# A change to a kernel

A Trainium2 kernel in Tile. Each change is traced through the code before it is run; then its result is given, and at the end why.

## The inputs

From the reference program:

~~~python
D_MODEL = 1024
BATCH = 1
SEQ = 1024
DEPTH = 2
GRID_W = 64
CTX_LEN = 256
N_EVEN = (DEPTH + 1) // 2
N_ODD = DEPTH // 2
EPS = 1e-6
RWKV_HEAD = 64
RWKV_HEADS = (3 * D_MODEL // 4) // RWKV_HEAD
RWKV_W = RWKV_HEADS * RWKV_HEAD
LORA_W = 64
LORA_A = 64
FOUR_GROUPS = 4
FOUR_W = D_MODEL - RWKV_W
FOUR_GROUP_W = FOUR_W // FOUR_GROUPS
MIX_W = RWKV_W + FOUR_W
N_SHIFT = 3 * RWKV_W + 2 * LORA_W + 2 * LORA_A
EVEN_IN = N_SHIFT + RWKV_W + 2 * FOUR_W
RWKV_GN_EPS = 64e-5
RET_HEADS = 8
RET_HEAD = D_MODEL // RET_HEADS
RET_W = RET_HEADS * RET_HEAD
ODD_IN = 4 * RET_W
RET_CHUNK = 128
ROPE_BASE = 10000.0
kernel_name = "hybrid_rwkv7_fnet_retention_dit"
_drawn_inputs = setup_inputs
def setup_inputs(seed: int = 0) -> dict:
    key = jax.random.key(seed)
    ks = jax.random.split(key, 24)
    f32 = jnp.float32
    nrm = lambda k, shape, s: jax.random.normal(k, shape, f32) * s
    D = D_MODEL
    gam = 1.0 - 2.0 ** (-5.0 - jnp.arange(RET_HEADS, dtype=f32))
    return {
        'x': nrm(ks[0], (BATCH, SEQ, D), 1.0),
        'c': nrm(ks[1], (BATCH, D), 1.0),
        'ctx': nrm(ks[2], (BATCH, CTX_LEN, D), 1.0),
        'c_ctx': nrm(ks[3], (D,), 1.0),
        'ada_w': nrm(ks[4], (DEPTH, D, 3 * D), D ** -0.5),
        'ada_b': nrm(ks[5], (DEPTH, 3 * D), 0.02),
        'norm_pre': 1.0 + nrm(ks[6], (DEPTH, D), 0.05),
        'norm_post': 1.0 + nrm(ks[7], (DEPTH, D), 0.05),
        'ev_w_in': nrm(ks[8], (N_EVEN, D, EVEN_IN), D ** -0.5),
        'ev_mu': jax.random.uniform(ks[9], (N_EVEN, N_SHIFT), f32),
        'ev_w0': jax.random.uniform(ks[10], (N_EVEN, 2, RWKV_W), f32, -4.0, 0.5),
        'ev_w2': nrm(ks[11], (N_EVEN, 2, LORA_W, RWKV_W), 0.1 * LORA_W ** -0.5),
        'ev_a0': nrm(ks[12], (N_EVEN, 2, RWKV_W), 0.5),
        'ev_a2': nrm(ks[13], (N_EVEN, 2, LORA_A, RWKV_W), 0.1 * LORA_A ** -0.5),
        'ev_k_k': 0.85 + nrm(ks[14], (N_EVEN, RWKV_W), 0.05),
        'ev_k_a': 1.0 + nrm(ks[15], (N_EVEN, RWKV_W), 0.05),
        'ev_r_k': nrm(ks[16], (N_EVEN, RWKV_HEADS, RWKV_HEAD), 0.1),
        'ev_lnx_g': 1.0 + nrm(ks[17], (N_EVEN, RWKV_W), 0.05),
        'ev_lnx_b': nrm(ks[18], (N_EVEN, RWKV_W), 0.02),
        'ev_w_out': nrm(ks[19], (N_EVEN, MIX_W, D), MIX_W ** -0.5),
        'od_w_in': nrm(ks[20], (N_ODD, D, ODD_IN), D ** -0.5),
        'od_decay_logit': (jnp.log(gam) - jnp.log1p(-gam)) + nrm(ks[21], (N_ODD, 2, RET_HEADS), 0.1),
        'od_w_out': nrm(ks[22], (N_ODD, RET_W, D), RET_W ** -0.5),
    }
def setup_inputs(seed=0):
    import zlib
    import numpy as np
    out = dict(_drawn_inputs(seed))
    spreads = {}
    factors = {'ev_w2': 4.58, 'ev_lnx_b': 4.288}
    for name, (base, spread) in spreads.items():
        noise = np.random.default_rng([zlib.crc32(name.encode()), seed]).standard_normal(out[name].shape)
        drawn = base * np.exp(spread * noise) if base else spread * noise
        out[name] = __import__('jax').numpy.asarray(drawn.astype(out[name].dtype))
    for name, factor in factors.items():
        out[name] = (out[name] * factor).astype(out[name].dtype)
    return out
~~~

## The kernel

This version passes the check below. Parts that the changes do not touch are left out, as marked.

~~~python
import math
from contextlib import ExitStack
import numpy as np
import concourse.bacc as bacc
import concourse.bass as bass
import concourse.tile as tile
from concourse import mybir
from concourse.bass_utils import run_bass_kernel_spmd
F32 = mybir.dt.float32
F32R = mybir.dt.float32r
AF = mybir.ActivationFunctionType
ALU = mybir.AluOpType
AX = mybir.AxisListType
PSUM = bass.MemoryType.PSUM
DRAM = bass.MemoryType.DRAM
CDEC = math.exp(-0.5)
T = 1280
BL = [(0, 256), (256, 512), (768, 512)]
EW = 3
NQ = 0
# ... lines 21 to 37 stand in the diff
KF2 = 5
RPL = {2:"l1",3:"b4 t",4:"l1",5:"T l1",6:"S l2",7:"l1 k4"}
AP = ()
KP = ()
VPL = {0:"B",2:"l2",3:"l2",4:"l2 q o0",5:"u",6:"o1 p"}
LPL = {0:"o0",1:"u",2:"o1 p",6:"b4"}
# ... lines 44 to 58 stand in the diff
TT = 1
TS = 7
RW = (2,1,1,1)
def host_consts():
    f = np.float32
    c = {}
    t = np.arange(128)
    c["ident"] = np.eye(128)
    same = (t[:, None] // 64) == (t[None, :] // 64)
    s = np.arange(64)
    a = s[:, None] < s[None, :]
    r = s[:, None] <= s[None, :]
# ... lines 71 to 79 left out
    c["mscan"] = np.broadcast_to((np.arange(384) % 64 != 0)[None], (128, 384))
# ... lines 81 to 104 left out
    inv = f(10000.0) ** (-np.arange(0, 64, 2, dtype=f) / f(64))
    ang = (rc[:, :, None] * inv.astype(f)).reshape(1024, 64).T.astype(np.float64)
# ... lines 107 to 110 left out
    c["xpos"] = np.broadcast_to(np.stack([t + 1, 128 - t], 0)[None], (128, 2, 128))
    c["zpos"] = np.concatenate([np.broadcast_to(127 - t[:, None], (128, 8)), np.broadcast_to(t[:, None], (128, 8))], 1)
# ... lines 113 to 148 left out
def pieces(d, p0, n):
# ... lines 150 to 153 left out
    if p0 < 256:
        m = min(n, 256 - p0)
        out.append((0, m, 256 - p0 - m))
    if m < n:
        out.append((m, n - m, 1536 - p0 - n))
# ... lines 159 to 168 left out
def load_consts(g, names, pool):
    nc = g.nc
    for n in names:
        ap = g.I[n]
        t = pool.tile(list(ap.shape), F32, name=n)
        nc.sync.dma_start(t, ap)
        g.K[n] = t
def setup(g, es):
    nc, tc = g.nc, g.tc
    cp = es.enter_context(tc.tile_pool(name="cp", bufs=1, reuse_waits="tile"))
    g.cp = cp
    es.enter_context(tc.manual_schedule())
# ... lines 181 to 193 left out
def derived(g):
# ... lines 195 to 197 left out
    def sl(n):
        nonlocal o
# ... lines 200 to 216 left out
    nc.vector.tensor_tensor(out=muc, in0=g.col("mu").unsqueeze(1).broadcast_to([128, 6, 20]),
                            in1=g.K["cls"].unsqueeze(2).broadcast_to([128, 6, 20]), op=ALU.mult)
# ... lines 219 to 233 left out
class LateAda:
    def __init__(self, g, pool):
        self.g, self.pool, self.todo, self.ld = g, pool, list(range(16)), []
        ada_sides(g, pool)
    def load(self, s, buf):
        n = self.todo.pop(0)
        self.g.nc.sync.dma_start(buf, self.g.I["ada_w"][1].rearrange("(k p) f -> p k f", p=128)[:, :, 128 * n : 128 * n + 128])
        self.ld.append((s, n, buf))
# ... lines 242 to 245 left out
        for f, (_, _, aw) in enumerate(ld):
# ... lines 247 to 260 left out
        for nm, src in (("adbb", g.I["ada_b"][l : l + 1, 2048 + f0 : 2048 + f0 + 256]), ("adnb", g.I["npost"][l : l + 1, f0 : f0 + 256])):
# ... lines 262 to 268 left out
    pa = pp.tile([128, 512], F32, tag="gen", name=f"pada{l}_{n}")
# ... lines 270 to 275 left out
def ada_columns(g, l, at, ap, pc):
# ... lines 277 to 282 left out
    dst = (g.shc, g.scc)[which][:, l, k0 : k0 + n, :]
# ... lines 284 to 287 left out
def ada_second(g, ld, ap, sp, pp):
    nc = g.nc
    mm = nc.tensor.matmul
    l, n = ld[:2]
    if n < 8:
        ada_columns(g, l, (n // 4, 2 * (n % 4)), ap, pp.tile([128, 512], F32, tag="gen", name=f"padc{l}_{n}"))
# ... lines 294 to 297 left out
            pg = pp.tile([128, 512], F32, tag="gen", name=f"padg{l}_{n}_{s}")
# ... lines 299 to 310 left out
        pt = pp.tile([128, 512], F32, tag="gen", name=f"ptr{name}_{k}")
# ... lines 312 to 316 left out
def split_T(g, pts, c0, l, s, hh, hl, sp):
    nc = g.nc
    for k in range(0, 8, 2):
# ... lines 320 to 325 left out
        eng = nc.gpsimd if k % 4 else nc.vector
        eng.tensor_tensor(out=ld, in0=hv, in1=hd.bitcast(F32), op=ALU.subtract)
class Ada:
    def __init__(self, g, es):
        self.g = g
        self.wp = es.enter_context(g.tc.tile_pool(name="awp", bufs=1, reuse_waits="tile"))
        self.sp = es.enter_context(g.tc.tile_pool(name="sp0", bufs=1, reuse_waits="tile"))
# ... lines 333 to 339 left out
        for _ in range(n):
# ... lines 341 to 345 left out
def front(g, A, load, split, steps):
    nc, tc = g.nc, g.tc
    hh, hl = g.hh, g.hl
    with ExitStack() as es:
        xp = es.enter_context(tc.tile_pool(name="xp", bufs=1, reuse_waits="tile"))
# ... lines 351 to 391 left out
        def modulate(i):
# ... lines 393 to 397 left out
            for k in (2 * i, 2 * i + 1):
                eng = nc.gpsimd if k % 2 == 0 else nc.vector
# ... lines 400 to 450 left out
        for i, (st, mv) in enumerate(((wh, g.hh), (wh, g.hl), (wl, g.hh))):
# ... lines 452 to 477 left out
def gate_tile(g, ps, ft):
    nc = g.nc
    pc, pl = ps
    dst = g.D["G"][6 + ft - 28] if ft >= 28 else g.D["G"][ft - 20]
# ... lines 482 to 494 left out
        for i, (st, mv) in enumerate(((wh, g.hh), (wh, g.hl), (wl, g.hh))):
# ... lines 496 to 519 left out
def fourier(g, i, fT):
    nc, fp, K = g.nc, g.fp, g.K
    mm, vt, gt_ = nc.tensor.matmul, nc.vector.tensor_tensor, nc.gpsimd
# ... lines 523 to 549 left out
        pt = g.gen.tile([128, 512], F32, tag="gen", name=f"pf{nm}")
        for j, (src, m) in enumerate(parts):
# ... lines 552 to 565 left out
    pt = g.gen.tile([128, 512], F32, tag="gen", name=f"pfc{i}")
# ... lines 567 to 571 left out
        pt = g.gen.tile([128, 512], F32, tag="gen", name=f"pfl{i}_{par}")
# ... lines 573 to 579 left out
class Pair:
# ... lines 581 to 610 left out
    def norm(self):
        g, p, nc = self.g, self.p, self.g.nc
        pn = g.gen.tile([128, 512], F32, tag="gen", name=f"pn{p}")
        for j in range(10):
            nc.tensor.matmul(pn[:, 2 * j : 2 * j + 2], lhsT=self.sq[:, 128 * j : 128 * j + 128], rhs=g.K["selh"], start=True, stop=True)
        self.rn = g.sm.tile([128, 20], F32, tag="rn", name=f"rn{p}")
        nc.vector.tensor_scalar(out=self.rn, in0=pn[:, :20], scalar1=1e-24, scalar2=None, op0=ALU.max)
        nc.gpsimd.tensor_tensor(out=self.rn, in0=self.rn, in1=g.K["mhalf"].broadcast_to([128, 20]), op=ALU.pow)
    def values(self):
# ... lines 620 to 622 left out
            pv = g.gen.tile([128, 512], F32, tag="gen", name=f"pvt{p}_{t0}")
# ... lines 624 to 627 left out
        for e in range(2):
            src = vt[64 * e : 64 * e + 64]
            dst = g.D["VT"][p // 2].rearrange("t (s e) x f -> e t s x f", e=2)
# ... lines 631 to 641 left out
        for src, w, wh, dst, bias in ((g.WL[d], g.LW["w2"], self.wh[0], sgd, g.w0h), (g.AL[d], g.LW["a2"], self.wh[1], thd, g.a0h)):
            for b0, bn in BL:
                pa = g.gen.tile([128, 512], F32, tag="gen", name=f"pa{p}_{d}_{b0}")
# ... lines 645 to 652 left out
        pb = g.gen.tile([128, 512], F32, tag="gen", name=f"pb{p}")
# ... lines 654 to 657 left out
    def spread(self):
        g, p, nc = self.g, self.p, self.g.nc
        self.kk = g.pt.tile([128, T], F32, tag="kk", name=f"kk{p}")
        src = g.D["RN"][p].rearrange("(j h) t -> h j t", h=2)
# ... lines 662 to 665 left out
        for b0, bn in BL:
# ... lines 667 to 678 left out
    def operands(self, d, hf):
# ... lines 680 to 708 left out
        nc.sync.dma_start(g.D["AR"][p // 2][:, 10 * hf : 10 * hf + 10, 2 * d + p % 2], ar)
        nc.sync.dma_start(g.D["BK"][p // 2][:, 10 * hf : 10 * hf + 10, 2 * d + p % 2], bk)
# ... lines 711 to 717 left out
    def bonus(self):
        g, p, nc, v = self.g, self.p, self.g.nc, self.v
        for b0, bn in BL:
            pb = g.gen.tile([128, 512], F32, tag="gen", name=f"pbo{p}_{b0}")
            u = self.kd[0][:, b0 : b0 + bn]
            nc.tensor.matmul(pb[:, :bn], lhsT=g.K["onesbd"], rhs=u, start=True, stop=True)
            nc.vector.tensor_tensor(out=u, in0=pb[:, :bn], in1=v[:, b0 : b0 + bn], op=ALU.mult)
            yield
        (nc.gpsimd if p == g.npair - 1 else nc.sync).dma_start(g.D["Y0"][p], self.kd[0])
def phaseA(g, B=None):
    nc, tc = g.nc, g.tc
    es, el, ep = ExitStack(), ExitStack(), ExitStack()
    hp = es.enter_context(tc.tile_pool(name="hp", side="right", bufs=1, reuse_waits="tile"))
    g.hh = hp.tile([128, 8, T], F32R, name="hh")
    g.hl = hp.tile([128, 8, T], F32R, name="hl")
    g.wp = es.enter_context(tc.tile_pool(name="wp", side="right", bufs=3, reuse_waits="tile"))
# ... lines 734 to 743 left out
    def split(j):
        if j < len(halves):
            i, h = halves[j]
            wts.setdefault(i, {})[h] = w_split(g, seq[i], h, raw.pop((i, h)))
    g.gen = ep.enter_context(tc.tile_pool(name="gna", bufs=2, space=PSUM, reuse_waits="tile"))
    g.pg = ep.enter_context(tc.tile_pool(name="pg", bufs=2, space=PSUM, reuse_waits="tile"))
    at = [2]
# ... lines 751 to 756 left out
    def gemm(plan={}):
        i = at[0]
        at[0] += 1
        out, steps = product(i)
        for k in range(8):
            if k % 4 == 0:
                ahead(2 * i + 2 + k // 4)
            next(steps)
            for f in plan.get(k, ()):
                f()
        return out
    def some(gen, n):
        def f():
            for _ in range(n):
                next(gen, 0)
# ... lines 772 to 816 left out
    g.sm = e1.enter_context(tc.tile_pool(name="smA", bufs=2, reuse_waits="tile"))
# ... lines 818 to 824 left out
    next(F0)
    F1 = fourier(g, 1, fourier_in(g, f1, 1))
    next(F1)
# ... lines 828 to 833 left out
    for p in range(g.npair + 1):
# ... lines 835 to 841 left out
        if not old:
            P.wsplit()
            P.square()
            P.norm()
            pr = gemm({0: [lambda: P.take(2, v)], 1: [some(lo0, 2)], 2: [some(lo0, 2)], 3: [some(lo0, 2)], KT: [P.turned, some(lo1, 2)], KF: [P.spread, some(lo1, 2)], 6: [some(lo1, 2)], 7: [some(keys, 4)]})
        elif P:
# ... lines 848 to 850 left out
            P.norm()
# ... lines 852 to 868 left out
    next(B, 0)
    g.mp = e1.enter_context(tc.tile_pool(name="mpG", bufs=GB, reuse_waits="tile"))
    g.pg = e1.enter_context(tc.tile_pool(name="pgG", bufs=4, space=PSUM, reuse_waits="tile"))
    for i in range(at[0], len(seq)):
        ahead(2 * i + 2)
        for k in gate_blocks(g, seq[i], wts[i]):
            if k == 3:
                ahead(2 * i + 3)
            next(B, 0)
    e1.close()
    es.close()
def phaseB(g):
    nc, tc = g.nc, g.tc
    mm = nc.tensor.matmul
    es, et = ExitStack(), ExitStack()
    K = g.K
    tail = Ctx()
    g.tail = tail
# ... lines 887 to 894 stand in the diff
    NG = g.npair // 2
# ... lines 896 to 901 stand in the diff
    ps2 = es.enter_context(tc.tile_pool(name="psc", side="right", bufs=1, space=PSUM, reuse_waits="tile"))
    PSC = ps2.tile([128, 2, 512], F32, name="psc")
    dr = es.enter_context(tc.tile_pool(name="drl", bufs=2, space=DRAM))
    ZS, Y2P, BKP, SCR, ARR = [], [], [], [], []
    def slots(pool, n0, n1, a0, a1, z):
        for i in range(a0, a1):
            ARR.append(pool.tile([128, 4, 128], F32, name=f"arr{i}"))
        for i in range(n0, n1):
            SCR.append(pool.tile([128, 4, 2, 128], F32, name=f"scr{i}"))
        for i in z:
            ZS.append(pool.tile([128, 4, 4, 64], F32, name=f"zs{i}"))
            nc.gpsimd.memset(ZS[i], 0.0)
    def inverse_of(s):
        return ZS[s // 4 % 3][:, s % 4]
    tail.consts = lambda: load_consts(g, ["cenbd"], tail.tp)
    for i in range(NB):
# ... lines 918 to 923 stand in the diff
    def gtile(name):
        return tail.gen.tile([128, 512], F32, tag="gen", name=name)
    def load_ops(s):
        if 0 <= s < NS:
            AR[s] = ARR[s % (L + 3)]
            nc.sync.dma_start(AR[s], g.D["AR"][s // 20][:, s % 20])
            BK[s] = BKP[s % NB]
            nc.sync.dma_start(BK[s], g.D["BK"][s // 20][:, s % 20])
    def load_v(k):
        if k < NS // 2:
            VU[k] = st.rp.tile([128, 2, 4, 2, 64], F32, tag="vu", name=f"vu{k}", bufs=2)
            if k % 10 == 0:
                nc.gpsimd.memset(VU[k][0:64, 0], 0.0)
            (nc.scalar if VQ else nc.sync).dma_start(VU[k][64:128].rearrange("p c x h v -> p c x (h v)"), g.D["VT"][k // 10][:, 2 * k % 20 : 2 * k % 20 + 2])
    def load_y(gi, b0):
        Y[gi, b0] = st.pd.tile([128, 2, 256], F32, tag="y", name=f"y{gi}_{b0}", bufs=NY)
        for q in range(2):
            nc.sync.dma_start(Y[gi, b0][:, q], g.D["Y0"][2 * gi + q][:, b0 : b0 + 256])
    def load_group(gi):
        if 0 <= gi < NG:
            PCS[gi] = st.sm.tile([128, 2, 2, 20], F32, tag="pc", name=f"pc{gi}")
            for q in range(2):
                nc.sync.dma_start(PCS[gi][:, :, q], g.D["PC"][2 * gi + q])
            if gi:
                load_y(gi, 0)
    def steps(m):
        return min(8, NS - 8 * m)
    def scores(s):
        for x in range(4):
            for h in range(2):
                for m in range(2):
                    mm(PSC[H[m], h, 128 * x : 128 * x + 128], lhsT=BK[s][H[h], x, H[m]], rhs=AR[s][H[h], x, :], start=True, stop=True, tile_position=(64 * h, 64 * m))
    def masked(s):
        sc = SC[s] = SCR[s % (L + 1)]
        for d in range(2):
# ... lines 959 to 967 stand in the diff
            nc.scalar.dma_start(BR[s], g.D["BK"][s // 20][:, s % 20])
    def arow(s):
        if 0 <= s < NS:
            for h in range(2):
                nc.scalar.copy(SC[s][0:64, :, h, 0:64], AR[s][H[h], :, 0:64])
    def tok(s):
        if 0 <= s < NS:
            BT[s] = st.rp.tile([128, 4, 128], F32, tag="bt", name=f"bt{s}", bufs=NT)
            pt = gtile(f"pt{s}")
            br = BR.pop(s)
# ... lines 978 to 995 stand in the diff
            n, k = 31 - s, s + 1
            tv = tp[:, : k * n].rearrange("p (a b) -> p a b", b=n)
            eng.tensor_tensor(out=tv, in0=ZZ[:, 0:k, s : s + 1].broadcast_to([U, k, n]), in1=TL[:, s : s + 1, s + 1 : 32].broadcast_to([U, k, n]), op=ALU.mult)
            zo = ZZ[:, 0:k, s + 1 : 32]
            eng.tensor_tensor(out=zo, in0=zo, in1=tv, op=ALU.add)
            if s < 30:
# ... lines 1002 to 1012 stand in the diff
        for c in range(4):
            nc.sync.dma_start(SC[4 * q + c][0:32, :, :, 0:32].rearrange("t x h s -> t (x h) s"), DX[32 * i + 8 * c : 32 * i + 8 * c + 8].rearrange("u t s -> t u s"))
        for b in range(2):
            for h in range(2):
                src = DZ[n * b + 32 * i : n * b + 32 * i + 32].rearrange("(i h) s t -> h s i t", h=2)[h]
                dst = ZS[q % 3][64 * h + 32 * b : 64 * h + 32 * b + 32, :, :, 32 * b : 32 * b + 32].rearrange("p c x t -> p (c x) t")
                nc.sync.dma_start(dst, src)
    def offd1(s):
# ... lines 1021 to 1027 stand in the diff
    def offd1_out(s):
        if not 0 <= s < NS:
# ... lines 1030 to 1050 stand in the diff
        for q in range(2):
            nc.sync.dma_start(cg[:, 2 + q], g.D["G"][2 * gi + q][:, bs])
        pc = gtile("pcen" + nm)
# ... lines 1054 to 1134 stand in the diff
        rows(ER[st.tick % len(ER)])
        yield
    rp = st.rp = es.enter_context(tc.tile_pool(name="rp", side="right", bufs=1, reuse_waits="tile"))
    slots(rp, E, L + 1, E + EA, L + 3, range(EZ, 3))
    st.pd = es.enter_context(tc.tile_pool(name="pd", bufs=2, reuse_waits="tile"))
    cq = es.enter_context(tc.tile_pool(name="cq", bufs=1, reuse_waits="tile"))
    sm = st.sm = es.enter_context(tc.tile_pool(name="sm", bufs=2, reuse_waits="tile"))
    late_ada = LateAda(g, cq)
    for i in range(2):
        Y2P.append(cq.tile([128, 2, 4, 64], F32, name=f"y2p{i}"))
        nc.gpsimd.memset(Y2P[i], 0.0)
    tail.gen = tail.eg.enter_context(tc.tile_pool(name="gen", bufs=2, space=PSUM, reuse_waits="tile"))
# ... lines 1147 to 1154 stand in the diff
        for j in AL.get(s, ()):
            late_ada.load(s, SCR[j % (L + 1)].rearrange("p x h t -> p (x h) t"))
    def late_sum(s):
# ... lines 1158 to 1169 stand in the diff
                continue
            if i != 4:
                buf = SCR[[j for j in range(NS - L - 1, NS) if j % (L + 1) >= E][min(i, 4)] % (L + 1)].rearrange("p x h t -> p (x h) t")
            else:
                buf = ZS[(NS // 4 - 2) % 3].rearrange("p c x t -> p (c x t)").rearrange("p (k t) -> p k t", t=128)
            if i in (2, 3):
                tail.pre[0][i - 2] = buf
                nc.sync.dma_start(buf, g.D["YT"][:, :, 128 * (i - 2) : 128 * (i - 1)].rearrange("k p t -> p k t"))
            else:
                k = len(tail.pre[1])
                tail.pre[1][k] = buf.rearrange("p k t -> p (k t)")
                nc.sync.dma_start(tail.pre[1][k], g.I["w_eo"][128 * k : 128 * k + 128, :])
    def fetch(s):
        nonlocal nl
        while nl <= ns + NB - 1 and nl < max(s, 0) + L + 3:
            load_ops(nl)
            nl += 1
    def scored():
        nonlocal ns
# ... lines 1189 to 1196 stand in the diff
            scores(ns)
# ... lines 1198 to 1204 stand in the diff
        rows(RW[i % 4])
    rows_until(0)
    offd1(0)
    offd1_out(0)
    tok(0)
    offd2(0)
    offd2_out(0)
    arow(0)
    load_late(1)
    for s in range(NS):
        gi, c = divmod(s, 20)
        st.s = s
        if c == 16:
            load_group(gi + 1)
        for b0 in {2: (256, 1024), 6: (512, 768)}.get(c, ()):
            load_y(gi, b0)
        ar, sc, vu, z = AR[s], SC[s], VU[s // 2][:, s % 2], inverse_of(s)
        pc = PCS[gi].rearrange("p d q c -> p (d q) c")[:, :, c : c + 1]
        rows_until(s + 1)
# ... lines 1224 to 1230 stand in the diff
        offd1_out(s + 1)
        if c % 2 == 0:
            PY = pw.tile([128, 4, 2, 64], F32, tag="py", name=f"pyo{s}", bufs=2)
        for x in range(4 if c else 0):
            for h in range(2):
                mm(PY[H[h], x, c % 2], lhsT=STS[s % 2][H[h], x], rhs=ar[H[h], x, 64:128], start=x == 0, stop=False, tile_position=(64 * h, 64 * h))
        for x in range(4):
# ... lines 1238 to 1257 stand in the diff
                tt(out=VU[(s + 1) // 2][0:64, (s + 1) % 2, :, h], in0=inc[H[h]], in1=pc[H[h]].broadcast_to([64, 4, 64]), op=ALU.mult)
            tt(out=STS[1 - s % 2], in0=inc, in1=pc.broadcast_to([128, 4, 64]), op=ALU.mult)
        if ahead:
            scored()
        fetch(s)
        slot(2)
        for x in range(4):
            for h in range(2):
                mm(PY[H[h], x, c % 2], lhsT=vu[:, x, h], rhs=sc[:, x, h, 64:128], start=c == 0 and x == 0, stop=x == 3, tile_position=(0, 64 * h))
        if c % 2 == 1:
            for d in range(2):
                (off, n, lo), = pieces(d, 64 * (c - 1), 128)
                b0 = lo // 256 * 256
                yv = Y[gi, b0][:, :, lo - b0 : lo - b0 + 128]
                if d == 1:
# ... lines 1273 to 1298 stand in the diff
    yield
class OutProj:
    def __init__(self, g, name, src, order, wp, yp, up, pp, nyr=1, pre=None):
        self.yr, self.st = pre or ({}, {})
        self.nw, self.nyr = len(self.st), nyr
        self.g, self.name, self.src, self.order = g, name, src, order
        self.yp, self.up, self.pp = yp, up, pp
        self.W = [[wp.tile([128, 1024], F32R, name=f"{name}{k}_{i}") for i in range(2)] for k in range(8)]
        self.y, self.ps = {}, {}
    def wfetch(self):
        k = self.nw
        self.nw += 1
        if k < 8:
            self.st[k] = self.up.tile([128, 1024], F32, tag="u", name=f"{self.name}s{k}")
            for e in range(2):
                fs = slice(512 * e, 512 * e + 512)
                self.g.nc.sync.dma_start(self.st[k][:, fs], self.g.I[self.name][128 * k : 128 * k + 128, fs])
    def weights(self, k):
        nc, st = self.g.nc, self.st.pop(k)
        wh, wl = self.W[k]
        for e in range(2):
            fs = slice(512 * e, 512 * e + 512)
            nc.scalar.copy(wh[:, fs], st[:, fs])
            nc.vector.tensor_tensor(out=wl[:, fs], in0=st[:, fs], in1=wh[:, fs].bitcast(F32), op=ALU.subtract)
        self.wfetch()
    def fetch(self, i, ks=slice(0, 8), eng=None):
        if i < len(self.order) and not (i in self.yr and ks.start == 0):
# ... lines 1326 to 1328 left out
            (eng or self.g.nc.sync).dma_start(self.yr[i][:, ks], self.src[ks, :, 128 * t : 128 * t + 128].rearrange("k p t -> p k t"))
    def split(self, i, ks=slice(0, 8)):
# ... lines 1331 to 1335 left out
        nc.scalar.copy(yh[:, ks], yr[:, ks])
# ... lines 1337 to 1341 left out
    def products(self, t, ks, bs=(0, 1)):
        if ks[0] == 0:
            self.ps[t] = self.pp.tile([128, 1024], F32, tag="wide", name=f"po{self.name}{t}_{bs[0]}")
        ps, (yh, yl) = self.ps[t], self.y[t]
        for k in ks:
            W = self.W[k]
            for i, (st, mv) in enumerate(((yh, W[0]), (yh, W[1]), (yl, W[0]))):
                for b in bs:
                    self.g.nc.tensor.matmul(ps[:, 512 * b : 512 * b + 512], lhsT=st[:, k, :], rhs=mv[:, 512 * b : 512 * b + 512], start=(k == 0 and i == 0), stop=(k == 7 and i == 2))
    def rows(self, t):
        nc, nm = self.g.nc, f"{self.name}{t}"
        u = self.up.tile([128, 1024], F32, tag="u", name="u" + nm)
# ... lines 1354 to 1356 left out
        return self.ps.pop(t), ss, u
# ... lines 1358 to 1360 left out
    def start(self):
        self.fetch(0)
        while self.nw < 3:
            self.wfetch()
        yield
        self.weights(0)
        self.load(0)
        yield
        self.weights(1)
        self.load(1)
        yield
        for t, k in self.plan():
# ... lines 1373 to 1375 left out
            yield
def phaseC(g, tail, hh, hl, wide, gen, pre, enter):
# ... lines 1378 to 1381 left out
    up = ey.enter_context(tc.tile_pool(name="upC", bufs=3, reuse_waits="tile"))
    order = [0, 1, 4, 5, 6, 7, 2, 3, 8, 9]
    O = OutProj(g, "w_eo", g.D["YT"], order, wp, yp, up, wide, pre=tail.pre)
# ... lines 1385 to 1388 left out
    def xload(i):
        if i < 10:
            t = order[i]
            xs[t] = tail.tp.tile([128, 1024], F32, tag="x1", name=f"x1_{t}")
# ... lines 1393 to 1399 left out
    def rest(i):
        t = order[i]
        x, u = xs.pop(t), us[t]
# ... lines 1403 to 1412 left out
    def evac(i):
        split_T(g, pts.pop(i), 128 * order[i], 1, 1 if order[i] < 2 else 0, hh, hl, tail.tp)
    pts = {}
    for i, _ in enumerate(O.start()):
        if i == TT or i >= TS:
            tail.step()
# ... lines 1419 to 1444 left out
    yield
# ... lines 1446 to 1448 left out
    tail.close()
def decay_setup(g, pool):
# ... lines 1451 to 1453 left out
    nc.sync.dma_start(x, g.I["dlog"].broadcast_to([128, 16]))
# ... lines 1455 to 1485 left out
    def tile(self, shape, dtype, tag, name):
        self.n += 1
        return self.p[self.n % 4].tile(shape, dtype, tag=tag, name=name)
def no_tail(g):
    tail, et = Ctx(), ExitStack()
    tail.tp = et.enter_context(g.tc.tile_pool(name="tp", bufs=2, reuse_waits="tile"))
    tail.eg = ExitStack()
    tail.gen = tail.eg.enter_context(g.tc.tile_pool(name="gen", bufs=3, space=PSUM, reuse_waits="tile"))
    tail.step, tail.close = lambda: None, et.close
    return tail
def phaseCD(g, tail):
    nc, tc = g.nc, g.tc
    mm = nc.tensor.matmul
    tt, stt = nc.vector.tensor_tensor, nc.vector.scalar_tensor_tensor
    with ExitStack() as es:
# ... lines 1501 to 1505 left out
        gm = es.enter_context(tc.tile_pool(name="gmD", side="right", bufs=2, space=PSUM, reuse_waits="tile"))
        gen = Gens(tail.gen, es.enter_context(tc.tile_pool(name="gxD", side="right", bufs=2, space=PSUM, reuse_waits="tile")))
        rp = er.enter_context(tc.tile_pool(name="wrD", side="right", bufs=2, reuse_waits="tile"))
# ... lines 1509 to 1517 left out
        def gtile(name):
            return gen.tile([128, 512], F32, tag="gen", name=name)
# ... lines 1520 to 1546 left out
        def split(i):
# ... lines 1548 to 1557 left out
            eng = nc.gpsimd if i > 1 else nc.vector
            eng.tensor_tensor(out=wl, in0=raw.pop(i), in1=wh.bitcast(F32), op=ALU.subtract)
        at = [0]
# ... lines 1561 to 1641 left out
        def states(o):
# ... lines 1643 to 1647 left out
            for i0 in (0, 4, 8):
                for d in range(2):
# ... lines 1650 to 1654 left out
                    for i in range(i0, min(i0 + 4, 9)):
                        r = L.hp.tile([128, 128], F32, tag=f"R{d}_{i}", name=f"R{h}_{d}_{i}")
                        src = ps[:, 128 * (i - i0) : 128 * (i - i0) + 128]
# ... lines 1658 to 1671 left out
                ss = L.hp.tile([128, 4], F32, tag="rv", name=f"rv{h}_{c0}", bufs=2)
# ... lines 1673 to 1684 left out
        def stats(o):
            for j, c0 in enumerate((0, 4)):
                rv = o.ss[j]
                nc.vector.tensor_scalar(out=rv, in0=rv, scalar1=4.0 / 128, scalar2=4.0 * 128 * 1e-6, op0=ALU.mult, op1=ALU.add)
                nc.gpsimd.tensor_tensor(out=rv, in0=rv, in1=K["mhalf"].broadcast_to([128, 4]), op=ALU.pow)
                yv = o.y2[:, 128 * c0 : 128 * c0 + 512].rearrange("p (c e) -> p c e", e=128)
                tt(out=yv, in0=yv, in1=rv.unsqueeze(2).broadcast_to([128, 4, 128]), op=ALU.mult)
        def normed(o):
            h = o.h
            for c0 in (0, 4):
                pb = gtile(f"pnb{h}_{c0}")
# ... lines 1696 to 1700 left out
        C = phaseC(g, tail, hh, hl, gm, gen, lambda: (load(0), load(1)), enter)
        next(C)
        old = None
        for h in range(8):
            o = Head()
            o.h = h
            if h % 2 == 0:
# ... lines 1708 to 1710 left out
                for t in (0, 2, 4, 6, 8) if h else (0, 4, 6, 2, 8):
                    if h == 0 and t == 6:
                        next(C, 0)
                        cp = es.enter_context(tc.tile_pool(name="cpD", bufs=1, reuse_waits="tile"))
# ... lines 1715 to 1718 left out
                        L.hp = es.enter_context(tc.tile_pool(name="hpD", bufs=1, reuse_waits="tile"))
                        L.vp.append(L.hp)
# ... lines 1721 to 1723 left out
                    if old and t < 6:
                        next(st, 0)
# ... lines 1726 to 1753 left out
            else:
                last_gates(o)
                er.close()
                E = phaseE(g, es, gm)
                next(E)
# ... lines 1759 to 1762 left out
        if EO:
            next(E)
        outputs(old)
        if not EO:
            next(E)
        next(E)
        stats(old)
        next(E)
        normed(old)
        next(E, 0)
def phaseE(g, es, wide):
    nc, tc = g.nc, g.tc
    wp = es.enter_context(tc.tile_pool(name="wpE", side="right", bufs=1, reuse_waits="tile"))
    yp = es.enter_context(tc.tile_pool(name="ypE", side="right", bufs=2, reuse_waits="tile"))
    up = es.enter_context(tc.tile_pool(name="upE", side="right", bufs=3, reuse_waits="tile"))
    O = OutProj(g, "w_oo", g.D["Y2"], list(range(8)), wp, yp, up, wide, 2)
# ... lines 1779 to 1784 left out
    def finish(t):
        ps, ss, u = O.rows(t)
        x = xs.pop(t)
# ... lines 1788 to 1791 left out
    def last(t):
        nm = f"{t}_l"
        x, vec = xs.pop(t), nc.vector
        u = up.tile([128, 1024], F32, tag="u", name="u" + nm)
        ss = [yp.tile([128, 1], F32, tag=f"sl{b}", name=f"sl{b}", bufs=1) for b in range(2)]
        hs = [slice(0, 512), slice(512, 1024)]
        v = up.tile([128, 1024], F32, tag="u", name="v" + nm)
# ... lines 1799 to 1811 left out
    lo, hi = slice(0, 6), slice(6, 8)
# ... lines 1813 to 1816 left out
    yield
# ... lines 1818 to 1821 left out
    yield
    plan = O.plan()
    for i, (t, k) in enumerate(plan[:E6]):
        if i == E5:
            yield
# ... lines 1827 to 1829 left out
    yield
# ... lines 1831 to 1852 left out
DSH = {
# ... lines 1854 to 1860 left out
    "AR": [3, 128, 20, 4, 128],
    "BK": [3, 128, 20, 4, 128],
    "X1": [8, 128, 1024],
    "Y2": [8, 128, 1024],
}
def body(g, es):
    setup(g, es)
    g.a_done = False
    B = phaseB(g)
    phaseA(g, B)
    g.a_done = True
    next(B)
    phaseCD(g, g.tail)
# ... lines 1874 to 1880 stand in the diff
    g.out = nc.dram_tensor("out_0_dram", [1024, 1024], F32, kind="ExternalOutput").ap()
    with tile.TileContext(nc) as tc, ExitStack() as es:
        g.tc = tc
        dp = es.enter_context(tc.tile_pool(name="scr", bufs=1, space=DRAM))
        for n, s in DSH.items():
            g.D[n] = dp.tile(s, F32, name="scr_" + n)
        body(g, es)
    nc.finalize()
    r = run_bass_kernel_spmd(nc, [arrays], core_ids=[0])
    return np.asarray(r.results[0]["out_0_dram"]).reshape(1, 1024, 1024)
~~~

## The check

Each version is built for the chip and then run in the instruction-level simulator with its race detector on. The run must end, and the outputs must be finite and agree with the reference within bounds. A version can fail by a data race, a semaphore race, a deadlock, NaN or inf, wrong values, a read of memory that it has not written, or a refusal by the build. The simulator fills memory that was never written with NaN and refuses most reads of bytes that still belong to an earlier tile. Tile gives a tile its slot at its first write; tiles of one tag take their slots in the order in which the code first writes them, while other ready work may be reordered; a deadlock over slots is found when the kernel is built. The race detector takes semaphore waits and drains, with what follows from them, as order. Queue order serves between TensorE's matmuls and transposes, except in the row-tile case below; on another engine it does not order a compute instruction's write after an earlier compute instruction's read, whatever the distance. It also counts as data races, when nothing orders them, two engines on one PSUM bank and 32-partition quadrant, reads included; two matmuls from different row tiles of one tiling mode into one bank and quadrant; and two Pool instructions in which different Q7 cores both read or both write the same 16 partitions, the cores being counted from each operand's start partition. A wait on an engine's compute instruction covers its earlier compute instructions. Most reads of SBUF or PSUM bytes last written under another tensor's name are refused, padding included.

## Change 1, to the kernel above

~~~diff
--- before.py
+++ after.py
@@ -21,17 +21,10 @@
 NB = 3
 NT = 2
 YS = 0
-BQ = 3
 EO = 1
 E5 = 0
 E6 = 3
-N1 = 0
-N2 = 1
-N3 = 0
-N4 = 1
-N5 = 0
 VQ = 0
-TQ = 1
 KT = 4
 KF = 5
 KT2 = 3
@@ -44,15 +37,17 @@
 AG = 1
 AL = {43:(42,),44:(43,),45:(44,),46:(42,),47:(43,),48:(45,),49:(42,),50:(43,),51:(45,),52:(42,),53:(43,),54:(45,),55:(42,),56:(43,),57:(42,),58:(43,)}
 NR = 2
-CU = (0, 5, 9)
-PR = 7
+CU = (2, 5)
+PR = 8
 EZ = 1
 ER = (2,2,2)
-SW = (4,4)
+SW = 2
 GB = 4
 EA = 3
 LL = 18
-WT = (3,6,3)
+WT = 2
+TD = 4
+NTL = 3
 PS = (50,51,57,58,57,58)
 RM = {1:(3,3,3,3)}
 NY = 6
@@ -887,8 +882,11 @@
     tail.tp = et.enter_context(tc.tile_pool(name="tp", bufs=2, reuse_waits="tile"))
     tail.eg = ExitStack()
     tail.close = et.close
+    def advance(j):
+        j[1] = next(j[0], None)
+        return j[1] is not None
     def step():
-        tail.jobs = [j for j in tail.jobs if next(j, 0) is None]
+        tail.jobs = [j for j in tail.jobs if advance(j)]
     tail.step = step
     ident = K["ident"]
     tt, stt = nc.vector.tensor_tensor, nc.vector.scalar_tensor_tensor
@@ -896,6 +894,7 @@
     NS = 20 * NG
     L = LL
     E = 8
+    PES, ACTS = "tensor", "scalar"
     H = [slice(0, 64), slice(64, 128)]
     cp = es.enter_context(tc.tile_pool(name="cpB", bufs=1, reuse_waits="tile"))
     load_consts(g, ["mask2"], cp)
@@ -918,6 +917,9 @@
         BKP.append(cp.tile([128, 4, 128], F32, name=f"bkp{i}"))
     slots(cp, 0, E, 0, E + EA, range(EZ))
     ip = cp
+    TLS = [ip.tile([128, 32, 32], F32, name=f"tl{i}") for i in range(NTL)]
+    ZZT = ip.tile([128, 32, 32], F32, name="zz")
+    TPT = ip.tile([128, 256], F32, name="tp")
     BR, AR, BK, VU, SC, BT, Y, PCS, DN = {}, {}, {}, {}, {}, {}, {}, {}, {}
     st = Ctx()
     st.out = nc.sync
@@ -959,9 +961,20 @@
             src = PSC[:, :, 256 * d : 256 * d + 256].rearrange("p h (q t) -> p q h t", q=2)
             tt(out=sc[:, 2 * d : 2 * d + 2], in0=src, in1=K["mask2"][:, d].unsqueeze(1).unsqueeze(1).broadcast_to([128, 2, 2, 128]), op=ALU.mult)
     def diag(s):
-        if s % 8 == 0:
-            DN[s // 8] = dr.tile([steps(s // 8), 8, 64, 64], F32, tag="dn", name=f"dn{s // 8}")
-        nc.sync.dma_start(DN[s // 8][s % 8].rearrange("u s t -> s u t"), SC[s][0:64, :, :, 0:64].rearrange("s x h t -> s (x h) t"))
+        m, c = divmod(s, 8)
+        if c == 0:
+            DN[m] = dr.tile([2, 8 * steps(m), 32, 32], F32, tag="dn", name=f"dn{m}")
+        for b in range(2):
+            bs = slice(32 * b, 32 * b + 32)
+            nc.sync.dma_start(DN[m][b, 8 * c : 8 * c + 8].rearrange("u s t -> s u t"), SC[s][bs, :, :, bs].rearrange("s x h t -> s (x h) t"))
+        dgs.append((s, st.tick + TD))
+    def gather(s):
+        m, c = divmod(s, 8)
+        for b in range(2):
+            u0 = 8 * steps(m) * b + 8 * c
+            nc.sync.dma_start(TLS[m % NTL][u0 : u0 + 8], DN[m][b, 8 * c : 8 * c + 8])
+        if c == 7 or s == NS - 1:
+            ivs.append((m, inv(m), st.tick + WT))
     def load_late(s):
         if 0 <= s < NS:
             BR[s] = st.rp.tile([128, 4, 128], F32, tag="br", name=f"br{s}", bufs=NR)
@@ -978,18 +991,9 @@
             for x in range(4):
                 nc.tensor.transpose(pt[:, 128 * x : 128 * x + 128], br[:, x, :], ident)
             nc.scalar.copy(BT[s].rearrange("p x f -> p (x f)"), pt)
-    def fetch_tl(m):
-        TL = ip.tile([16 * steps(m), 32, 32], F32, tag="tl", name=f"tl{m}")
-        n = 8 * steps(m)
-        src = DN[m].rearrange("c u s t -> (c u) s t")
-        for b in range(2):
-            bs = slice(32 * b, 32 * b + 32)
-            (nc.sync if TQ else nc.gpsimd).dma_start(TL[n * b : n * b + n], src[:, bs, bs])
-        return TL
-    def inv(m, TL):
+    def inv(m):
         U, eng = 16 * steps(m), nc.gpsimd
-        ZZ = ip.tile([U, 32, 32], F32, tag="z", name=f"z{m}")
-        tp = ip.tile([U, 256], F32, tag="tp", name=f"tp{m}")
+        TL, ZZ, tp = TLS[m % NTL][:U], ZZT[:U], TPT[:U]
         eng.memset(ZZ, 0.0)
         eng.memset(ZZ.rearrange("p s t -> p (s t)")[:, ::33], 1.0)
         for s in range(31):
@@ -1002,11 +1006,11 @@
                 yield
         DZ = dr.tile([U, 32, 32], F32, tag="dz", name=f"dz{m}")
         eng.dma_start(DZ, ZZ)
+        eng.tensor_copy(out=TL[: U // 2].rearrange("p t s -> p s t"), in_=ZZ[: U // 2])
         DX = dr.tile([U // 2, 32, 32], F32, tag="dx", name=f"dx{m}")
-        eng.tensor_copy(out=TL[: U // 2].rearrange("p t s -> p s t"), in_=ZZ[: U // 2])
         eng.dma_start(DX, TL[: U // 2])
         for i in range(steps(m) // 4):
-            back.append((2 * m + i, st.tick + st.wait[1], DZ, DX))
+            back.append((2 * m + i, st.tick + st.wait, DZ, DX))
         yield
     def bring(q, t, DZ, DX):
         n, i = 8 * steps(q // 2), q % 2
@@ -1021,7 +1025,7 @@
         if not 0 <= s < NS:
             return
         sc = SC[s]
-        py = UP[:, 256:384]
+        py = IN[:, 256:384]
         for x in range(4):
             for h in range(2):
                 mm(py[H[h], 32 * x : 32 * x + 32], lhsT=sc[0:64, x, h, 0:64], rhs=sc[0:64, x, h, 0:32], start=True, stop=True, tile_position=(0, 64 * h))
@@ -1030,21 +1034,22 @@
             return
         for h in range(2):
             r0 = 64 * h + 32
-            nc.scalar.copy(Y2P[s % 2][r0 : r0 + 32, h, :, 0:32], UP[r0 : r0 + 32, 256:384].rearrange("p (x t) -> p x t", t=32))
+            nc.scalar.copy(Y2P[s % 2][r0 : r0 + 32, h, :, 0:32], IN[r0 : r0 + 32, 256:384].rearrange("p (x t) -> p x t", t=32))
     def offd2(s):
         if not 0 <= s < NS:
             return
         Z = inverse_of(s)
+        st.py = gtile(f"py{s}")
         for x in range(4):
             for h in range(2):
-                mm(UP[H[h], 384 + 32 * x : 416 + 32 * x], lhsT=Y2P[s % 2][:, h, x, :], rhs=Z[:, x, 32:64], start=True, stop=True, tile_position=(0, 64 * h))
+                mm(st.py[H[h], 32 * x : 32 * x + 32], lhsT=Y2P[s % 2][:, h, x, :], rhs=Z[:, x, 32:64], start=True, stop=True, tile_position=(0, 64 * h))
     def offd2_out(s):
         if not 0 <= s < NS:
             return
         Z = inverse_of(s)
         for h in range(2):
-            nc.scalar.copy(Z[64 * h : 64 * h + 32, :, 32:64], UP[64 * h : 64 * h + 32, 384:512].rearrange("p (x t) -> p x t", t=32))
-    def norm(gi, b0):
+            nc.scalar.copy(Z[64 * h : 64 * h + 32, :, 32:64], st.py[64 * h : 64 * h + 32, 0:128].rearrange("p (x t) -> p x t", t=32))
+    def norm(gi, b0, live):
         y, nm = Y.pop((gi, b0)), f"{gi}_{b0}"
         bs = slice(b0, b0 + 256)
         cg = tail.tp.tile([128, 4, 256], F32, tag="x1", name="cg" + nm)
@@ -1054,81 +1059,68 @@
         for i in range(4):
             ys = slice(128 * (i % 2), 128 * (i % 2) + 128)
             mm(pc[:, 128 * i : 128 * i + 128], lhsT=y[:, i // 2, ys], rhs=K["cenbd"], start=True, stop=True)
-        if gi == NG - 1 and c == 19:
-            yield
+        yield ACTS
         sq = tail.tp.tile([128, 512], F32, tag="hv", name="sq" + nm)
         x = cg[:, 0:2].rearrange("p q t -> p (q t)")
         nc.scalar.copy(x, pc)
         nc.scalar.activation(sq, pc, AF.Square)
         rv = tail.tp.tile([128, 8], F32, tag="rv", name="rv" + nm)
-        yield
         nc.vector.reduce_sum(rv, sq.rearrange("p (a v) -> p a v", v=64), axis=AX.X)
         nc.vector.tensor_scalar(out=rv, in0=rv, scalar1=1.0 / 64, scalar2=64e-5, op0=ALU.mult, op1=ALU.add)
         nc.gpsimd.tensor_tensor(out=rv, in0=rv, in1=K["mhalf"].broadcast_to([128, 8]), op=ALU.pow)
-        if N1:
-            yield
         xv = x.rearrange("p (a v) -> p a v", v=64)
-        (nc.gpsimd if N2 else nc.vector).tensor_tensor(out=xv, in0=xv, in1=rv.unsqueeze(2).broadcast_to([128, 8, 64]), op=ALU.mult)
-        yield
+        nc.gpsimd.tensor_tensor(out=xv, in0=xv, in1=rv.unsqueeze(2).broadcast_to([128, 8, 64]), op=ALU.mult)
+        yield PES
+        if live:
+            yield ACTS
+            yield PES
         pb = gtile("pgn" + nm)
         for i in range(4):
             nc.tensor.transpose(pb[:, 128 * i : 128 * i + 128], x[:, 128 * i : 128 * i + 128], ident)
-        if N3:
-            yield
+        yield ACTS
         for q in range(2):
             p = 2 * gi + q
             nc.scalar.activation(cg[:, q], pb[:, 256 * q : 256 * q + 256], AF.Identity, bias=g.lbh[:, p : p + 1], scale=g.lgh[:, p : p + 1])
-        if N4:
-            yield
-        (nc.gpsimd if N5 else nc.vector).tensor_tensor(out=cg[:, 0:2], in0=cg[:, 0:2], in1=cg[:, 2:4], op=ALU.mult)
+        nc.vector.tensor_tensor(out=cg[:, 0:2], in0=cg[:, 0:2], in1=cg[:, 2:4], op=ALU.mult)
         for q in range(2):
             st.out.dma_start(g.D["YT"][2 * gi + q][:, bs], cg[:, q])
-        yield
-    ivs, nms, new, back, ajobs = [], [], [], [], []
-    st.tick, st.wait, st.s = 0, (1, 1), -1
-    def begin():
-        m = new.pop(0)[0]
-        ivs.append([m, inv(m, fetch_tl(m)), st.tick + st.wait[0]])
+    ivs, nms, back, dgs, ajobs = [], [], [], [], []
+    st.tick, st.wait, st.s = 0, SW, -1
     def row():
         if next(ivs[0][1], 0) == 0:
             ivs.pop(0)
     def rows(n):
         st.tick += 1
-        if back and st.tick >= back[0][1] and (st.s >= 4 * back[0][0] - BQ or not back[0][0] % 2) and len(ZS) == 3:
+        if dgs and st.tick >= dgs[0][1]:
+            gather(dgs.pop(0)[0])
+        if back and st.tick >= back[0][1] and (back[0][0] == 0 or len(ZS) == 3 and st.s >= 4 * back[0][0] - 8):
             bring(*back.pop(0))
-        if new and st.tick >= new[0][1] and not ivs:
-            begin()
         for _ in range(n):
             if ivs and st.tick >= ivs[0][2]:
                 row()
     def slot(j):
         rows(RM.get(ivs[0][0] if ivs else -1, RW)[j])
     def rows_until(s):
-        while new and new[0][0] <= s // 8:
-            begin()
+        while dgs and dgs[0][0] // 8 <= s // 8:
+            gather(dgs.pop(0)[0])
         while ivs and ivs[0][0] <= s // 8:
             row()
         while back and back[0][0] <= s // 4:
             bring(*back.pop(0))
-    def norms(n):
-        for _ in range(n):
-            if nms:
-                if next(nms[0], 0) == 0:
-                    nms.pop(0)
-                    norms(1)
+    def stage(s, kind):
+        for j in list(nms if s >= NS - 5 else nms[:1]):
+            if j[1] == kind and not advance(j):
+                nms.remove(j)
     for s in range(NB):
         load_ops(s)
     for _ in range(EW):
         yield
-    st.wait = SW
     for s in range(E):
         scores(s)
         masked(s)
         diag(s)
         if s + NB < E + EA:
             load_ops(s + NB)
-        if s == 7:
-            new.append((0, st.tick + 2))
         rows(0)
         yield
     while not g.a_done:
@@ -1147,8 +1139,9 @@
     pw = es.enter_context(tc.tile_pool(name="pw", side="right", bufs=1, space=PSUM, reuse_waits="tile"))
     STS = [cq.tile([128, 4, 64], F32, name=f"state{i}") for i in range(2)]
     WT1 = cq.tile([128, 4, 64], F32, name="wt")
-    WS = pw.tile([128, 512], F32, name="ws")
-    UP = pw.tile([128, 512], F32, name="up")
+    WU = pw.tile([128, 512], F32, name="wu")
+    WS, UP = WU[:, 0:256], WU[:, 256:512]
+    IN = pw.tile([128, 512], F32, name="inc")
     nl, ns = E + EA, E
     tail.pre = ({}, {})
     def late_load(s):
@@ -1158,12 +1151,6 @@
         m = len([x for x in late_ada.ld if x[0] <= s - AG or s == NS - 1])
         if m:
             ajobs.extend(late_ada.first(gtile, min(m, 2)))
-    def stage(s):
-        nonlocal nms
-        if s < NS - 5:
-            norms(1)
-        else:
-            nms = [j for j in nms if next(j, 0) is None]
     def pre(s):
         for i, v in enumerate(PS):
             if s != v:
@@ -1189,8 +1176,6 @@
         masked(ns)
         diag(ns)
         ns += 1
-        if ns % 8 == 0 or ns == NS:
-            new.append(((ns - 1) // 8, st.tick + WT[0]))
     def more(s):
         if ns <= min(s + L, NS - 1):
             fetch(s)
@@ -1198,7 +1183,6 @@
             scored()
     load_v(0)
     load_late(0)
-    st.wait = WT[1:]
     load_group(0)
     for i in range(PR):
         more(-1)
@@ -1224,7 +1208,7 @@
         for x in range(4):
             for h in range(2):
                 mm(WS[H[h], 64 * x : 64 * x + 64], lhsT=sc[:, x, h, 0:64], rhs=vu[:, x, h], start=True, stop=True, tile_position=(0, 64 * h))
-        nc.scalar.copy(WT1.rearrange("p x v -> p (x v)"), WS[:, 0:256])
+        nc.scalar.copy(WT1.rearrange("p x v -> p (x v)"), WS)
         slot(0)
         pre(s)
         offd1(s + 1)
@@ -1238,20 +1222,21 @@
             for h in range(2):
                 mm(UP[H[h], 64 * x : 64 * x + 64], lhsT=z[H[h], x], rhs=WT1[H[h], x], start=True, stop=True, tile_position=(64 * h, 64 * h))
         for h in range(2):
-            nc.scalar.copy(vu[0:64, :, h], UP[H[h], 0:256].rearrange("p (x v) -> p x v", v=64))
+            nc.scalar.copy(vu[0:64, :, h], UP[H[h]].rearrange("p (x v) -> p x v", v=64))
         ahead = ns <= min(s + L, NS - 1)
         if ahead:
             scores(ns)
         slot(1)
         arow(s + 1)
+        stage(s, ACTS)
         if s % 2 == 0:
             load_v(s // 2 + 1)
         if c < 19:
             for x in range(4):
-                pst = WS[:, 256 + 64 * x : 320 + 64 * x]
+                pst = IN[:, 64 * x : 64 * x + 64]
                 for h in range(2):
                     mm(pst[H[h]], lhsT=BT[s][:, x, H[h]], rhs=vu[:, x, h], start=True, stop=True, tile_position=(0, 64 * h))
-            inc = WS[:, 256:512].rearrange("p (x v) -> p x v", v=64)
+            inc = IN[:, 0:256].rearrange("p (x v) -> p x v", v=64)
             if c:
                 tt(out=inc, in0=inc, in1=STS[s % 2], op=ALU.add)
             for h in range(2):
@@ -1273,26 +1258,28 @@
                     yv = yv[:, :, ::-1]
                 tt(out=yv, in0=PY[:, 2 * d : 2 * d + 2].rearrange("p q c t -> p q (c t)"), in1=yv, op=ALU.add)
         offd2(s + 1)
+        offd2_out(s + 1)
         tok(s + 1)
-        offd2_out(s + 1)
         if s == YS:
             load_y(0, 0)
         if s == 2:
             tail.consts()
         load_late(s + 2)
         late_load(s)
-        stage(s)
         late_sum(s)
         while ajobs:
             late_ada.second(ajobs.pop(0))
+        for b0 in {3: (0,), 15: (512, 768), 19: (256, 1024)}.get(c, ()):
+            nms.append([norm(gi, b0, s < NS - 5), PES])
+        stage(s, PES)
         if s in CU:
             more(s)
-        for b0 in {3: (0,), 15: (512, 768), 19: (256, 1024)}.get(c, ()):
-            nms.append(norm(gi, b0))
         slot(3)
     st.out = nc.gpsimd
     while len(nms) > 2:
-        nms = [j for j in nms[:-2] if next(j, 0) is None] + nms[-2:]
+        for j in list(nms[:-2]):
+            if not advance(j):
+                nms.remove(j)
     tail.jobs = nms
     tail.step()
     es.close()
@@ -1874,7 +1861,7 @@
 def kernel(**inputs):
     arrays = host_arrays({k: np.asarray(v) for k, v in inputs.items()})
     arrays.update(host_consts())
-    nc = bacc.Bacc("TRN2", target_bir_lowering=False, num_devices=1)
+    nc = bacc.Bacc("TRN2", target_bir_lowering=False, num_devices=1, dynamic_dma_scratch_size=8192)
     g = Ctx()
     g.nc, g.K, g.D, g.npair = nc, {}, {}, 6
     g.I = {k: nc.dram_tensor(k, v.shape, mybir.dt.from_np(v.dtype), kind="ExternalInput").ap() for k, v in arrays.items()}
~~~

### Trace

1. Hunks, in order:
 - Constants: `BQ`, `N1..N5`, `TQ` go; `CU=(2,5)`, `PR=8`, `SW=2`, `WT=2`, `TD=4`, `NTL=3`.
 - `advance` stores what a job yields; `PES`, `ACTS` are strings.
 - Three `TLS`, one `ZZT` and one `TPT` in `cpB` replace the tags `tl`, `z`, `tp`.
 - `diag` writes two 32x32 blocks to DRAM `dn`; `gather` fills `TLS` after `TD` ticks and queues `inv`.
 - `inv` uses fixed buffers; the copy moves before the `DX` tile call.
 - `offd1` uses `IN[:,256:384]`; `offd2` uses a `gen` tile.
 - `norm` yields kinds; it is pushed ahead of `stage(s, PES)` in the same trip.
 - `rows`, `rows_until` and `bring` take a new gate.
 - `WU` holds `WS` and `UP`; `IN` holds the increment.
 - The loop order changes around `offd2_out`, `stage` and `more`.
 - DMA scratch is set to 8192.

2. Space. The old inverse buffers are 4096 + 4096 + 1024 = 9216 bytes per partition. The new ones are 3*4096 + 4096 + 1024 = 17408, so growth is 8192. The Trainium skill's SBUF page gives 16 KiB of descriptor scratch per partition; 8192 returns 8192. The sum is level. PSUM: `PSC` 2, `gen` 2, `WU` 1, `IN` 1, `py` 2, which is 8 banks, as before.

3. Does the smaller scratch overflow? The Pool DMAs of `phaseB` are `DZ` (128 rows of 4096 bytes), `DX` (64 rows) and the `YT` stores ([128,256]), all few contiguous runs. Nothing printed emits thousands of descriptors on that queue. A small uncertainty remains about builder limits.

4. `diag` shapes. m=0, c=0: `DN` is [2,64,32,32]; `DN[0][b,0:8]` as s,u,t is [32,8,32]; the source `SC[s][bs,:,:,bs]` as s,(x h),t is [32,8,32]. m=7: steps(7)=min(8,60-56)=4, so `DN` is [2,32,32,32]; `gather` has u0=32b+8c with c up to 3, so rows 0..63 are filled, and U=64. For m=0, u0=64b+8c fills 128. `s == NS - 1` queues m=7. Every `TL` row that `inv` reads has been written.

5. Can `gather(m+3)` be emitted over a `TL` still needed by `inv(m)`? After the prologue ns=16; trip s adds one, and `more` at 2 and 5 adds two, so ns reaches s+18 at the top of later trips. Score 8m+24 comes at s=8m+6. `rows_until(s+1)` had already exhausted `ivs` up to m at s=8m-1. `inv(m)`, its `TL` copy and its `DX` DMA precede it in code, and Tile orders the overlap on one tile. `ZZT` is shared, but `ivs` runs one generator at a time. Closed.

6. `dn`, `dz`, `dx` are tiles of the DRAM pool `drl`, opened with `bufs=2`. `DN[2]` is first written at ns=16, in trip 0 after m=0 was gathered. For m=1, `bring(3)` needs st.s>=4, while `inv(3)` cannot start before score 31, near s=13. No deadlock over these tiles is seen.

7. The `bring` gate. `ZS[q%3]` was last used by q-3, whose last step is 4q-9. The condition `st.s >= 4q-8` is one trip later. `rows_until(s+1)` forces q at s=4q-1, also later. With q=0 only `ZS[0]` is needed and it exists in the early phase. `bring` for q>0 waits for three `ZS`. Correct.

8. The score ring of 19. At s=2 after `scored`, ns=19 goes to slot 0, whose step is over. At s=5, ns=23 goes to slot 4, also over. In general s+18 uses slot s-1. `AR` has 21 slots and `fetch` bounds nl by max(s,0)+21. Holds.

9. Banks. `WU`: `WS` products have K=128 at (0,64h); `UP` products have K=64 at (64h,64h). Within `UP`, the two row tiles write different quadrants. `WS` and `UP` are of different tiling modes, and `UP` waits for `WT1` anyway. `IN`: `offd1` has K=64 at (0,64h), the increment K=128 at (0,64h), so no second row tile enters. `offd2` in `gen` has K=128. The former sharing of one bank by `offd1` (row 0) and `UP` (row 64) disappears.

10. ACT reading one half of `WU` while PE writes the other? `UP` needs `WT1`, which ACT makes from `WS`; the next `WS` meets the ACT read of `UP`, and Tile serialises engine pairs on a bank within a tensor. The same covers DVE on `IN[:,0:256]` against the next `offd1`. Every product in these banks has `start=True, stop=True`, so a cleared bit, which the PSUM page of the Trainium skill says covers the whole bank, loses no partial sum.

11. `offd2` reads `Z[:,x,32:64]`, including a block stale from q-3. `Y2P` is zero outside rows 64h+32.., and the stale block lies at rows 64h..64h+31 and is finite (memset first), so the product is unaffected. `offd2_out` reads rows 64h..+31, columns 0:128 of `st.py`, all written.

12. `gen` slots against held norm tiles. `pcen` is written at `stage(s, PES)` and released at `stage(s+1, ACTS)`; between them no `gtile` appears. At s=55 two norms hold both slots until 56's ACTS, ahead of `offd2(57)`. Then two `pgn` are held until 57. At s=59 two `pcen` are held; `tail.step()` evacuates them. `late_sum` runs when none is held.

13. In the tail the new `yield ACTS` holds two `pgn` from i=1 (`TT`) to i=7 (`TS`). Could phaseC need a `gen` bank between? `O.start` gives i=0..2 before the plan, and one output tile needs k=0..7, so no tile is complete before about i=10; transposes follow that. Some of those lines are left out. `cg` is released at i=7, earlier than the old i=9.

14. Norm queue. A live norm takes three trips: c=15 gives 15, 18; c=19 gives 21, 24; c=3 gives 27. `Y` has 6 slots: `Y0_0` (3), `Y0_512` (15), `Y0_768` (18) and `Y0_256` (21) are released before `Y1_256` and `Y1_1024` at s=22, and `Y0_1024` (24) before s=26, so each finds a free slot. Group 2: starts 35, 38, 41, 44, 47, done at 50, before the mode change at 55. `YT` tiles 0 and 1 are fetched at 57 and 58, after 50. Each norm is pushed after the `tt` into its block: c=3 finishes 0..255, c=15 both 512 and 768, c=19 both 256 and 1024.

15. `advance` on a finished generator returns False and the job is removed from `nms` while the loop walks a copied list; all yields are strings. `norm` no longer reads `c`. `st.wait` is an integer everywhere.

16. Weighing. No certain fault found. The riskiest new access is the `TLS[m%3]` overwrite, closed by `while ivs and ivs[0][0] <= s // 8` well before it; the next is the pair of `pgn` held across i=1..7, where hidden phaseC lines and the halved scratch leave a residual risk. The forecast is a pass.

Verdict before the run: it passes the check (chance of passing: 82 in 100).

### Result

The version passed the check.

## Why change 1 passed

A near version deadlocked:

~~~text
DeadlockException: Deadlock detected!
Tile padb11_12109 (needed by I-12110, InstMatmult from kernel.py::242) is waiting for a slot of tag 'gen' of pool 'gen' (bufs=2); all of that tag's slots are held by pcen2_512_12096, pcen2_768_12104.
If the tiles on a line above must be live at the same time, raise bufs= for their tag or give some of them another tag.
  line 1855, in kernel: with tile.TileContext(nc) as tc, ExitStack() as es:
~~~

From that version to this one (the hunks that bear on the fault; 11 others are left out):

~~~diff
--- before.py
+++ after.py
@@ -1253,10 +1267,10 @@
         load_late(s + 2)
         late_load(s)
+        late_sum(s)
+        while ajobs:
+            late_ada.second(ajobs.pop(0))
         for b0 in {3: (0,), 15: (512, 768), 19: (256, 1024)}.get(c, ()):
             nms.append([norm(gi, b0, s < NS - 5), PES])
         stage(s, PES)
-        late_sum(s)
-        while ajobs:
-            late_ada.second(ajobs.pop(0))
         if s in CU:
             more(s)
~~~

The tightest place is tag `gen`, two slots. At s=55, c=15, so `nms.append` pushes two norms, and since 55 >= NS-5, `stage(s, PES)` advances both. `pcen2_512` and `pcen2_768` then fill the tag until the ACTS stage of trip 56.

The change keeps this safe by running `late_sum(s)` and `late_ada.second(ajobs.pop(0))` before the push and `stage(s, PES)`. In trip 56, `stage(s, ACTS)` reads both `pcen` tiles before `offd2` and `tok` ask for `gen`. The `pgn` pair taken at trip 56's PES stage is likewise released at trip 57's ACTS stage.

The near version put `late_sum` and `second` after `stage(s, PES)`. Its message names `padb11` waiting while exactly those two `pcen` tiles hold all slots. The trip matches: the load of s=54 is n=11, and with AG=1 it is summed at s=55. The code that would release the `pcen` tiles comes only in trip 56, later than the request, and under `tc.manual_schedule()` ScalarE issues in code order, with its copy out of `padb11` ahead of its reads of `pcen`, so nothing can free one. That rule is Tile's, and the message fits it. Eleven other hunks also differ between the two versions and are not printed here, but the message names only `gen`.

On a chip. No chip run of this version is shown, and a pass in the simulator leaves that open.

The trace in hindsight. Step 12 decided it: "At s=55 two norms hold both slots until 56's ACTS" and "late_sum runs when none is held" is the ordering the near version lacked.

Step 14 has a wrong label: "Group 2: starts 35, 38, 41, 44, 47". Trips 35 to 44 start the gi=1 blocks 512, 768, 256, 1024; only 47 is a gi=2 block, (2, 0). The remaining gi=2 norms start at 55 and 59. Its end at 50, before the fetches at 57 and 58, stands.

Step 16 ranked the `TLS[m%3]` overwrite first, though `gen` was the tighter place.

The pass settles, for build and simulator, the halved scratch of steps 2 and 3 and the `pgn` pair held from i=1 to i=7 in step 13, which rested partly on left-out phaseC lines.

To carry over. When jobs that hold tiles of a two-slot tag across a trip are advanced together, list every request for that tag until the stage that releases them. Check above all the trip where one job at a time becomes two.
